# Held-row phase of the routed expert layer: respacing the Scalar and GpSimd split pieces and fetching the Scalar engine's routing scales half a row ahead

A Trainium2 kernel in raw Bass, reviewed for correctness before it was run.

## The reference

~~~python
import jax, jax.numpy as jnp
from jax import lax
import numpy as np
D_MODEL = 1024
BATCH = 1
SEQ = 256
DEPTH = 1
D_MIX = D_MODEL
D_CONV = D_MIX // 2
D_ATTN = D_MIX - D_CONV
CONV_WIDTH = 3
ATTN_HEADS = 8
HEAD_DIM = D_ATTN // ATTN_HEADS
MOBA_BLOCK = 256
MOBA_TOPK = 3
Q_CHUNK = 128
D_PROJ = 3 * D_CONV + 3 * D_ATTN
PEER_HEADS = 8
PEER_NKEYS = 128
PEER_N = PEER_NKEYS * PEER_NKEYS
PEER_DKEY = 256
PEER_TOPK = 16
PEER_CHUNK = 128
EPS = 1e-6
NEG = -1e30
kernel_name = "hymba_conv_moba_peer_block"
def rmsnorm(x, g):
    xf = x.astype(jnp.float32)
    y = xf * lax.rsqrt(jnp.mean(xf * xf, axis=-1, keepdims=True) + EPS)
    return (y * g.astype(jnp.float32)).astype(x.dtype)
def short_conv_mixer(b_gate, c_gate, h, conv_w):
    u = c_gate * h
    y = lax.conv_general_dilated(
        u, conv_w[:, None, :].astype(u.dtype), window_strides=(1,),
        padding=[(CONV_WIDTH - 1, 0)], dimension_numbers=("NWC", "WIO", "NWC"),
        feature_group_count=D_CONV)
    return b_gate * y
def moba_attention(q, k, v):
    b_, s_, h_, hd = q.shape
    nb = -(-s_ // MOBA_BLOCK)
    pad = nb * MOBA_BLOCK - s_
    kp = jnp.pad(k, ((0, 0), (0, pad), (0, 0), (0, 0)))
    vp = jnp.pad(v, ((0, 0), (0, pad), (0, 0), (0, 0)))
    kb = kp.reshape(b_, nb, MOBA_BLOCK, h_, hd).transpose(0, 3, 1, 2, 4)
    vb = vp.reshape(b_, nb, MOBA_BLOCK, h_, hd).transpose(0, 3, 1, 2, 4)
    k_mean = jnp.mean(kb.astype(jnp.float32), axis=3)
    qh = q.transpose(0, 2, 1, 3)
    gate = jnp.einsum("bhsd,bhnd->bhsn", qh.astype(jnp.float32), k_mean)
    own = jnp.arange(s_, dtype=jnp.int32) // MOBA_BLOCK
    past = jnp.arange(nb, dtype=jnp.int32)[None, :] < own[:, None]
    gate = jnp.where(past[None, None], gate, NEG)
    k_sel = min(MOBA_TOPK, nb)
    _, sel = lax.top_k(gate, k_sel)
    valid = sel < own[None, None, :, None]
    nc = s_ // Q_CHUNK
    q_c = qh.reshape(b_, h_, nc, Q_CHUNK, hd).transpose(0, 2, 1, 3, 4).reshape(b_ * nc, h_, Q_CHUNK, hd)
    sel_c = sel.reshape(b_, h_, nc, Q_CHUNK, k_sel).transpose(0, 2, 1, 3, 4).reshape(b_ * nc, h_, Q_CHUNK, k_sel)
    val_c = valid.reshape(b_, h_, nc, Q_CHUNK, k_sel).transpose(0, 2, 1, 3, 4).reshape(b_ * nc, h_, Q_CHUNK, k_sel)
    b_idx = jnp.repeat(jnp.arange(b_, dtype=jnp.int32), nc)
    c_idx = jnp.tile(jnp.arange(nc, dtype=jnp.int32), b_)
    scale = 1.0 / math_sqrt(hd)
    def step(args):
        qc, selc, validc, bi, ci = args
        kbb = kb[bi]
        vbb = vb[bi]
        k_g = jax.vmap(lambda kh, sh: kh[sh])(kbb, selc)
        v_g = jax.vmap(lambda vh, sh: vh[sh])(vbb, selc)
        q_pos = ci * Q_CHUNK + jnp.arange(Q_CHUNK, dtype=jnp.int32)
        own_b = (ci * Q_CHUNK) // MOBA_BLOCK
        k_own = lax.dynamic_index_in_dim(kbb, own_b, axis=1, keepdims=False)
        v_own = lax.dynamic_index_in_dim(vbb, own_b, axis=1, keepdims=False)
        s_sel = jnp.einsum("hqd,hqkjd->hqkj", qc, k_g).astype(jnp.float32) * scale
        s_sel = jnp.where(validc[..., None], s_sel, NEG).reshape(h_, Q_CHUNK, k_sel * MOBA_BLOCK)
        s_own = jnp.einsum("hqd,hjd->hqj", qc, k_own).astype(jnp.float32) * scale
        k_pos = own_b * MOBA_BLOCK + jnp.arange(MOBA_BLOCK, dtype=jnp.int32)
        s_own = jnp.where(k_pos[None, None, :] <= q_pos[None, :, None], s_own, NEG)
        p = jax.nn.softmax(jnp.concatenate([s_sel, s_own], axis=-1), axis=-1)
        p_sel = p[..., : k_sel * MOBA_BLOCK].reshape(h_, Q_CHUNK, k_sel, MOBA_BLOCK).astype(v.dtype)
        p_own = p[..., k_sel * MOBA_BLOCK:].astype(v.dtype)
        return (jnp.einsum("hqkj,hqkjd->hqd", p_sel, v_g)
                + jnp.einsum("hqj,hjd->hqd", p_own, v_own))
    o = lax.map(step, (q_c, sel_c, val_c, b_idx, c_idx))
    o = o.reshape(b_, nc, h_, Q_CHUNK, hd).transpose(0, 1, 3, 2, 4)
    return o.reshape(b_, s_, h_ * hd)
def math_sqrt(n):
    return float(np.sqrt(n))
def peer_ffn(x, w_query, sub_keys1, sub_keys2, expert_down, expert_up):
    b_, s_, d_ = x.shape
    t = b_ * s_
    half = PEER_DKEY // 2
    def step(xc):
        qry = (xc @ w_query).reshape(PEER_CHUNK, PEER_HEADS, PEER_DKEY)
        s1 = jnp.einsum("chd,hnd->chn", qry[..., :half], sub_keys1).astype(jnp.float32)
        s2 = jnp.einsum("chd,hnd->chn", qry[..., half:], sub_keys2).astype(jnp.float32)
        v1, i1 = lax.top_k(s1, PEER_TOPK)
        v2, i2 = lax.top_k(s2, PEER_TOPK)
        cand = (v1[..., :, None] + v2[..., None, :]).reshape(PEER_CHUNK, PEER_HEADS, PEER_TOPK * PEER_TOPK)
        cidx = (i1[..., :, None] * PEER_NKEYS + i2[..., None, :]).reshape(PEER_CHUNK, PEER_HEADS, PEER_TOPK * PEER_TOPK)
        top_s, pos = lax.top_k(cand, PEER_TOPK)
        eidx = jnp.take_along_axis(cidx, pos, axis=-1)
        g = jax.nn.softmax(top_s, axis=-1).astype(xc.dtype)
        u = expert_down[eidx]
        act = jax.nn.gelu(jnp.einsum("chkd,cd->chk", u, xc), approximate=False)
        vv = expert_up[eidx]
        return jnp.einsum("chk,chkd->cd", g * act, vv)
    out = lax.map(step, x.reshape(t // PEER_CHUNK, PEER_CHUNK, d_))
    return out.reshape(b_, s_, d_)
def setup_inputs(seed: int = 0) -> dict:
    key = jax.random.key(seed)
    ks = jax.random.split(key, 16)
    f32 = jnp.float32
    nrm = lambda k, shape, sc: jax.random.normal(k, shape, f32) * sc
    gain = lambda k, n: 1.0 + 0.02 * jax.random.normal(k, (DEPTH, n), f32)
    return {
        "x": jax.random.normal(ks[0], (BATCH, SEQ, D_MODEL), f32),
        "norm_mix_g": gain(ks[1], D_MODEL),
        "w_in": nrm(ks[2], (DEPTH, D_MODEL, D_PROJ), D_MODEL ** -0.5),
        "conv_w": nrm(ks[3], (DEPTH, CONV_WIDTH, D_CONV), CONV_WIDTH ** -0.5),
        "norm_conv_out_g": gain(ks[4], D_CONV),
        "norm_attn_out_g": gain(ks[5], D_ATTN),
        "w_out": nrm(ks[6], (DEPTH, D_MIX, D_MODEL), D_MIX ** -0.5),
        "norm_ffn_g": gain(ks[7], D_MODEL),
        "peer_w_query": nrm(ks[8], (DEPTH, D_MODEL, PEER_HEADS * PEER_DKEY), D_MODEL ** -0.5),
        "peer_sub_keys1": nrm(ks[9], (DEPTH, PEER_HEADS, PEER_NKEYS, PEER_DKEY // 2), (PEER_DKEY // 2) ** -0.5),
        "peer_sub_keys2": nrm(ks[10], (DEPTH, PEER_HEADS, PEER_NKEYS, PEER_DKEY // 2), (PEER_DKEY // 2) ** -0.5),
        "peer_down": nrm(ks[11], (DEPTH, PEER_N, D_MODEL), D_MODEL ** -0.5),
        "peer_up": nrm(ks[12], (DEPTH, PEER_N, D_MODEL), 0.5),
        "final_norm_g": 1.0 + 0.02 * jax.random.normal(ks[13], (D_MODEL,), f32),
    }
def reference(x, norm_mix_g, w_in, conv_w, norm_conv_out_g, norm_attn_out_g, w_out,
              norm_ffn_g, peer_w_query, peer_sub_keys1, peer_sub_keys2, peer_down,
              peer_up, final_norm_g):
    b_, s_, _ = x.shape
    for l in range(DEPTH):
        h = rmsnorm(x, norm_mix_g[l])
        proj = h @ w_in[l]
        b_gate, c_gate, h_c, q, k, v = jnp.split(
            proj, [D_CONV, 2 * D_CONV, 3 * D_CONV, 3 * D_CONV + D_ATTN, 3 * D_CONV + 2 * D_ATTN], axis=-1)
        y_conv = short_conv_mixer(b_gate, c_gate, h_c, conv_w[l])
        y_attn = moba_attention(q.reshape(b_, s_, ATTN_HEADS, HEAD_DIM),
                                k.reshape(b_, s_, ATTN_HEADS, HEAD_DIM),
                                v.reshape(b_, s_, ATTN_HEADS, HEAD_DIM))
        mixed = jnp.concatenate([rmsnorm(y_conv, norm_conv_out_g[l]),
                                 rmsnorm(y_attn, norm_attn_out_g[l])], axis=-1)
        x = x + mixed @ w_out[l]
        x = x + peer_ffn(rmsnorm(x, norm_ffn_g[l]), peer_w_query[l], peer_sub_keys1[l],
                         peer_sub_keys2[l], peer_down[l], peer_up[l])
    return rmsnorm(x, final_norm_g)
_drawn_inputs = setup_inputs
def setup_inputs(seed=0):
    import zlib
    import numpy as np
    out = dict(_drawn_inputs(seed))
    spreads = {}
    factors = {}
    for name, (base, spread) in spreads.items():
        noise = np.random.default_rng([zlib.crc32(name.encode()), seed]).standard_normal(out[name].shape)
        drawn = base * np.exp(spread * noise) if base else spread * noise
        out[name] = __import__('jax').numpy.asarray(drawn.astype(out[name].dtype))
    for name, factor in factors.items():
        out[name] = (out[name] * factor).astype(out[name].dtype)
    return out
~~~

## The kernel before

This version passed the check below.

Parts that the change does not touch are left out, as marked.

~~~python
import concourse.bass as bass
from concourse import mybir
from contextlib import ExitStack
P = 128
T = 256
TT = T // P
D = 1024
KC = D // P
HEADS, HD = 8, 64
NKEYS = 128
PH, TOPK = 8, 16
EPS = 1e-6
NEG = -1e30
LOWEST = -3.4e38
QK0, V0, CONV0, WOUT0, WQ0, DOWN0 = 0, 8, 12, 24, 32, 48
EARLY = 32
HELD = 8
AHEAD = EARLY + HELD
HELD0 = DOWN0 + EARLY
PAIR0 = DOWN0 + AHEAD
PAIRS = NKEYS - AHEAD
UP0 = PAIR0 + 2 * PAIRS
BLOCKS = UP0 + AHEAD
RING = 4
POOL0 = WQ0 + RING
MIXED_LO = UP0 + RING
QUAD = 4
GROUPS = T // QUAD
SPAN = GROUPS // HELD
BY_POOL = QUAD - 2
HIGH_AT = (1, 2)
LOW_AT = (4, 5, 6, 7)
LOOK = 2
(ACT_V, ACT_ROOT_MIXER, ACT_EXP, ACT_PICKED) = range(1, 5)
(X_MIXED, X_MIXED_B, PICKED_SCORES) = range(1, 4)
NORM_X, NORM_X_MIXED, NORM_FINAL = range(3)
SPLIT_X, SPLIT_MIXER, SPLIT_X_MIXED = 0, 4, 12
PE_NORMS, PE_PICKED = range(1, 3)
DVE_PICKED = 62
def split_by_pool(n):
    if CONV0 <= n < WOUT0 or POOL0 <= n < PAIR0:
        return True
    return n < MIXED_LO and n % 2 == 0
POOL_SPLITS = [sum(split_by_pool(m) for m in range(n + 1)) for n in range(BLOCKS)]
def pool_splits(n):
    return POOL_SPLITS[n]
def raw_use(n):
    if n < HELD0:
        return n // RING + 1
    if n < PAIR0:
        return HELD0 // RING + (n - HELD0) // 2 + 1
    return HELD0 // RING + (HELD // 2 if n % RING < 2 else 0) + (n - PAIR0) // RING + 1
def dve_splits(n):
    return n + 1 - POOL_SPLITS[n]
def block_kernel(nc, x, stream, keys, columns, consts, final_g, x_mixed_dram, out):
    f32, f32r, u32, bf16 = mybir.dt.float32, mybir.dt.float32r, mybir.dt.uint32, mybir.dt.bfloat16
    ALU, ACT, AX = mybir.AluOpType, mybir.ActivationFunctionType, mybir.AxisListType
    ctx = ExitStack()
    with ctx:
        def sb(name, shape, dt=f32):
            return ctx.enter_context(nc.sbuf_tensor(name, shape, dt))
        def sem(name):
            return ctx.enter_context(nc.semaphore(name))
        big = sb("big", [P, NKEYS * T])
        experts = big[:, :].rearrange("p (i t) -> p i t", t=T)
        raw = sb("raw", [P, RING, D])
        hi = sb("hi", [P, RING, D], f32r)
        lo = sb("lo", [P, RING, D], f32r)
        act_hi = sb("act_hi", [P, KC, T], f32r)
        act_lo = sb("act_lo", [P, KC, T], f32r)
        gelu_ring = sb("gelu_ring", [P, 2, T])
        w_hi = sb("w_hi", [P, 2, T], f32r)
        w_lo = sb("w_lo", [P, 2, T], f32r)
        picked_T = sb("picked_T", [P, 2, T])
        picked_i = sb("picked_i", [P, T], bf16)
        iota_quad = sb("iota_quad", [P, NKEYS, QUAD], bf16)
        hot_i = sb("hot_i", [P, RING, NKEYS, QUAD], bf16)
        ident = sb("ident", [P, P])
        iota = sb("iota", [P, P])
# ... lines 80 to 126 left out
        x_again = view(20 * T, TT, D)
        hot_w = raw[:, 2:4, :].rearrange("p a (b u n) -> p (a b) u n", b=2, u=QUAD)
        hot_j = [w.rearrange("p a (u n) -> p (a u) n", n=NKEYS) for w in (w_hi[:, :, :], w_lo[:, :, :])]
        hot_j += [hi[:, 2, b * QUAD * NKEYS:(b + 1) * QUAD * NKEYS].rearrange("p (u n) -> p u n", n=NKEYS)
                  for b in range(2)]
        root, rstd, eps = stats[:, 2:4], stats[:, 4:6], stats[:, 48:49]
# ... lines 133 to 137 left out
        gate_sum = stats[:, 24:40]
        scales = stats[:, 6:6 + 2 * SPAN * (QUAD - BY_POOL)].rearrange("p (a g u) -> p a g u", g=SPAN, u=QUAD - BY_POOL)
        g_mix, g_out, g_ffn = cols[:, 0:8], cols[:, 8:16], cols[:, 16:24]
        conv_w = cols[:, 24:36].rearrange("p (c w) -> p c w", w=3)
        acc = ctx.enter_context(nc.psum_tensor("acc", [P, 4, 512], f32))
        front = ctx.enter_context(nc.psum_tensor("front", [P, 4, 512], f32))
# ... lines 144 to 146 left out
        def held_view(r, b):
            return acc[:, :, :].rearrange("p a n -> p (a n)")[:, bass.ds(r * T + b * HELD // 2 * T, T)]
        def mixer_hi(c):
            return w_hi[:, c, :] if c < 2 else act_hi[:, c, :]
        def mixer_lo(c):
            return w_lo[:, c, :] if c < 2 else act_lo[:, c, :]
        routed = [bank[:, :] for bank in work + proj]
        x_spilled = sem("x_spilled")
# ... lines 155 to 198 left out
        hot_weighted = sem("hot_weighted")
        scales_ready = sem("scales_ready")
        hot_weighted_act = sem("hot_weighted_act")
        router_ready = sem("router_ready")
# ... lines 203 to 207 left out
        def wait_low(eng, n):
            if split_by_pool(n):
                eng.wait_ge(lo_by_pool, pool_splits(n))
            else:
                eng.wait_ge(lo_by_dve, dve_splits(n))
        def piece(g, groups):
# ... lines 214 to 216 left out
        def _(sp):
            def load(n, s):
                sp.dma_start(raw[:, s, :], stream[bass.ds(n, 1), :, :].rearrange("a p n -> (a p) n")
                             ).then_inc(raw_loaded[s], 16)
            def refill(first, last, waits):
                with sp.Fori(0, (last - first) // RING) as r:
                    for s in range(RING):
                        semaphore, start, step = waits(s)
                        sp.wait_ge(semaphore, r * step + start)
                        load(r * RING + (first + s), s)
            def taking_turns(first):
                def waits(s):
                    n = first - RING + s
                    if s % 2 == 0:
                        return lo_by_pool, pool_splits(n), 2
# ... lines 232 to 252 left out
            rest = BLOCKS - 2 * RING
            def by_dve(first):
                return lambda s: (lo_by_dve, dve_splits(first - RING + s), RING)
            refill(MIXED_LO + RING, rest, by_dve(MIXED_LO + RING))
            sp.wait_ge(w_lo_ready, 28)
# ... lines 258 to 265 left out
        def _(pool):
            def split(n, s):
                pool.wait_ge(hi_ready, n + 1)
                pool.tensor_tensor(lo[:, s, :], raw[:, s, :], hi[:, s, :].bitcast(f32),
                                   ALU.subtract).then_inc(lo_by_pool, 1)
            def every_other(first, last):
                with pool.Fori(0, (last - first) // RING) as r:
                    for s in (0, 2):
                        split(r * RING + (first + s), s)
            def every(first, last):
                with pool.Fori(0, (last - first) // RING) as r:
                    for s in range(RING):
                        split(r * RING + (first + s), s)
            every_other(QK0, CONV0)
            every(CONV0, WOUT0)
# ... lines 281 to 283 left out
            pool.wait_ge(act_step, ACT_PICKED)
            with pool.Fori(0, HELD // RING) as r:
                for b in range(RING):
                    for g in range(SPAN):
                        at = RING * SPAN * r + (b * SPAN + g)
                        pool.wait_ge(hot_ready, at + 1)
                        weight = picked_T[:, 1, bass.ds(at * QUAD, BY_POOL)]
                        pool.tensor_tensor(hot_w[:, g % RING, 0:BY_POOL, :],
                                           hot_i[:, g % RING, :, 0:BY_POOL].rearrange("p n u -> p u n"),
                                           weight.unsqueeze(2).to_broadcast([P, BY_POOL, NKEYS]),
                                           ALU.mult).then_inc(hot_weighted, 1)
                        if g in LOW_AT:
                            if g == LOW_AT[0]:
                                pool.wait_ge(hi_ready, r * RING + (HELD0 + b + 2))
                            s, part = (b + 1) % 2, piece(g, LOW_AT)
                            done = pool.tensor_tensor(lo[:, s, part], raw[:, s, part], hi[:, s, part].bitcast(f32),
                                                      ALU.subtract)
                            if g == LOW_AT[-1]:
                                done.then_inc(lo_by_pool, 1)
            split(PAIR0 + 2, 2)
            every_other(PAIR0 + RING, MIXED_LO)
        @block.scalar
        def _(act):
            def high(n, s, loaded=None):
                act.wait_ge(raw_loaded[s], 16 * raw_use(n) if loaded is None else loaded)
                act.activation(hi[:, s, :], raw[:, s, :], ACT.Copy).then_inc(hi_ready, 1)
            def highs(first, r, s):
                high(None, s, r * 16 + 16 * raw_use(first + s))
            def norm(which, source, scratch, waits):
                for t in range(TT):
# ... lines 314 to 317 left out
                    act.activation(root[:, t:t + 1], sumsq[:, which, t:t + 1], ACT.Sqrt, bias=eps,
                                   scale=1.0 / D).then_inc(root_ready, 1)
            def transposed_high(gains, first):
                for k in range(KC):
                    act.wait_ge(turned, first + k // 2 + 1)
                    done = act.activation(act_hi[:, k, :], acc_view(k), ACT.Copy, scale=gains[:, k:k + 1])
                    if k % 2:
                        done.then_inc(act_high, 1)
# ... lines 326 to 338 left out
            with act.Fori(0, (V0 - QK0) // RING) as r:
                for s in range(RING):
                    act.wait_ge(block_used, r * RING + (s + 1))
                    act.activation(qk_T[:, bass.ds(r * RING + s, 1), :], proj[s % 2][:, 0:T].unsqueeze(1),
                                   ACT.Copy).then_inc(proj_taken, 1)
                    highs(RING, r, s)
            for n in range(V0, CONV0):
                act.wait_ge(block_used, n + 1)
                if n == CONV0 - 1:
                    act.activation(v_sb, acc[:, 0:2, :], ACT.Copy).then_inc(act_step, 1)
                high(n + RING, n % RING)
            def mixer_high(c):
                if c < 4:
                    act.wait_ge(conv_taken, 2 * c + 2)
                act.activation(mixer_hi(c), mixer_T[:, c, :], ACT.Copy, scale=g_out[:, c:c + 1]).then_inc(act_high, 1)
            for st in range(WOUT0 - CONV0):
                n, c = CONV0 + st, st // 3
                act.wait_ge(block_used, n + 1)
                if st % 3 == 0:
                    if c >= 2:
                        act.wait_ge(conv_taken, 2 * (c - 2) + 1)
                    act.activation(c_gate[:, c % 2, :], proj[n % 2][:, 0:T], ACT.Copy).then_inc(proj_taken, 1)
                if 2 <= st < HEADS + 2:
                    h = st - 2
                    act.wait_ge(turned_ready, h + 1)
                    if h >= 2:
                        act.wait_ge(head_ready, h - 1)
                    act.activation(probs_T[:, h % 2, :], acc[:, 2 + h % 2, 0:384], ACT.Copy
                                   ).then_inc(turned_taken, 1)
                if st < HEADS:
# ... lines 369 to 374 left out
                    act.activation(probs[:, b, P:384], masked[:, b, P:384], ACT.Exp,
                                   bias=neg_max[:, b, 1:2], accum_out=prob_sum[:, b, 1:2]
                                   ).then_inc(exp_ready, 1)
                if 3 <= st < HEADS + 3 and st % 2 == 0:
                    h = st - 3
                    act.wait_ge(head_ready, h + 1)
                    act.activation(mixer_T[:, 4 + h // 2, :], acc[:, (h // 2) % 2, 0:T], ACT.Copy)
                    act.activation(mixer_sq[:, 4 + h // 2, :], acc[:, (h // 2) % 2, 0:T], ACT.Square
                                   ).then_inc(heads_taken, 1)
# ... lines 384 to 401 left out
            act.dma_start(x_mixed_dram.rearrange("(t p) n -> p t n", p=P), x_mixed).then_inc(x_spilled, 16)
            transposed_high(g_ffn, KC // 2)
            act.wait_ge(block_used, WQ0)
            high(WQ0 + RING - 1, RING - 1)
            def key_scores_out(q):
                for t in range(TT):
                    act.wait_ge(key_scores, TT * q + t + 1)
                    act.activation(scores[:, t, 4 * q:4 * q + 4, :],
                                   work[t][:, :].rearrange("p (h n) -> p h n", n=NKEYS),
                                   ACT.Copy).then_inc(key_scores_taken, 1)
            for k in range(DOWN0 - WQ0):
                act.wait_ge(block_used, WQ0 + k + 1)
                act.activation(query_T[:, k, :], proj[k % 2][:, 0:T], ACT.Copy).then_inc(proj_taken, 1)
                high(WQ0 + k + RING, k % RING)
                if k >= 6 and k % 4 == 2:
                    key_scores_out((k - 6) // 4)
            key_scores_out(3)
            act.preload_act_table(ACT.Gelu)
            with act.Fori(0, EARLY // RING - 1) as r:
                for s in range(RING):
                    act.wait_ge(block_used, r * RING + (DOWN0 + s + 1))
                    act.activation(experts[:, bass.ds(r * RING + s, 1), :], proj[s % 2][:, 0:T].unsqueeze(1),
                                   ACT.Gelu).then_inc(proj_taken, 1)
                    highs(DOWN0 + RING, r, s)
            for s in range(RING):
                i = EARLY - RING + s
                act.wait_ge(block_used, DOWN0 + i + 1)
                act.activation(experts[:, i, :], proj[s % 2][:, 0:T], ACT.Gelu).then_inc(proj_taken, 1)
                if s == 0:
                    high(HELD0, 0)
                    act.wait_ge(dve_ready, PICKED_SCORES)
                    act.activation(picked[:, 2], picked[:, 2], ACT.Exp).then_inc(act_step, 1)
                    act.preload_act_table(ACT.Gelu)
                if s == RING - 2:
                    act.wait_ge(pe_step, PE_PICKED)
                    act.activation(picked_i[:, :], work[0][:, 0:T], ACT.Copy)
                    act.activation(picked_T[:, 0, :], work[0][:, T:2 * T], ACT.Copy)
                    act.activation(picked_T[:, 1, :], work[1][:, 0:T], ACT.Copy).then_inc(act_step, 1)
            act.wait_ge(x_spilled, 16)
            def weight(g, s, scale):
                act.wait_ge(hot_ready, g + 1)
                for u in range(BY_POOL, QUAD):
                    done = act.activation(hot_w[:, s, u, :], hot_i[:, s, :, u], ACT.Copy,
                                          scale=scale[:, u - BY_POOL:u - BY_POOL + 1])
                done.then_inc(hot_weighted_act, 1)
            def held_row(r, b, last=False):
                count = SPAN - LOOK if last else SPAN
                ahead = picked_T[:, 1, bass.ds(r * (2 * SPAN * QUAD) + (b * SPAN + LOOK) * QUAD, count * QUAD)]
                act.activation(scales[:, b, 0:count], ahead.rearrange("p (g u) -> p g u", u=QUAD)[:, :, BY_POOL:QUAD],
                               ACT.Copy).then_inc(scales_ready, 1)
                act.wait_ge(scales_ready, r * 2 + (b + 1))
                for g in range(SPAN):
                    at = r * (2 * SPAN) + (b * SPAN + g)
                    if g in HIGH_AT:
                        slot, part = (b + 1) % 2, piece(g, HIGH_AT)
                        if g == HIGH_AT[0]:
                            act.wait_ge(raw_loaded[slot], r * 16 + 16 * raw_use(HELD0 + b + 1))
                        done = act.activation(hi[:, slot, part], raw[:, slot, part], ACT.Copy)
                        if g == HIGH_AT[-1]:
                            done.then_inc(hi_ready, 1)
                    if g < count:
                        weight(at + LOOK, (g + LOOK) % RING, scales[:, b, g, :])
                    act.wait_ge(router_ready, at + 1)
                    act.activation(experts[:, EARLY:NKEYS, bass.ds(at * QUAD, QUAD)]
                                   .rearrange("p i u -> p u i"),
                                   routed[g % RING].rearrange("p (u i) -> p u i", i=NKEYS)[:, :, EARLY:NKEYS],
                                   ACT.Copy).then_inc(router_act, 1)
                act.wait_ge(block_used, r * 2 + (HELD0 + b + 1))
                act.activation(held_view(r, b), held_view(r, b), ACT.Gelu).then_inc(proj_taken, 1)
            for g in range(LOOK):
                weight(g, g, picked_T[:, 1, g * QUAD + BY_POOL:g * QUAD + QUAD])
            with act.Fori(0, HELD // 2 - 1) as r:
                for b in range(2):
                    held_row(r, b)
            held_row(HELD // 2 - 1, 0)
            held_row(HELD // 2 - 1, 1, True)
            high(PAIR0 + 1, 1)
            def weight_high(m, b, ready):
                act.wait_ge(w_ready, ready)
                act.activation(w_hi[:, b, :].unsqueeze(1), experts[:, m, :], ACT.Copy).then_inc(w_hi_ready, 1)
            for b in range(2):
                weight_high(slice(b, b + 1), b, b + 1)
            for s in (2, 3):
                high(PAIR0 + s, s)
            with act.Fori(0, PAIRS // 2) as r:
                for b in range(2):
                    act.wait_ge(block_used, r * 4 + (PAIR0 + 2 * b + 1))
                    act.wait_ge(w_ready, r * 2 + (AHEAD + b - 1))
                    act.activation(gelu_ring[:, b, :], proj[b][:, 0:T], ACT.Gelu).then_inc(proj_taken, 1)
                    highs(PAIR0 + RING, r, 2 * b)
                    act.wait_ge(block_used, r * 4 + (PAIR0 + 2 * b + 2))
                    weight_high(bass.ds(r * 2 + (b + 2), 1), b, r * 2 + (b + 3))
                    highs(PAIR0 + RING, r, 2 * b + 1)
            with act.Fori(0, AHEAD // RING - 1) as r:
                for s in range(RING):
                    act.wait_ge(block_used, r * RING + (UP0 + s + 1))
                    weight_high(bass.ds(r * RING + (PAIRS + s + 2), 1), s % 2, r * RING + (PAIRS + s + 3))
                    highs(UP0 + RING, r, s)
            for s in range(2):
                m = NKEYS - 2 + s
                act.wait_ge(block_used, BLOCKS - RING + s + 1)
                weight_high(slice(m, m + 1), s, m + 1)
            act.preload_act_table(ACT.Sqrt)
            norm(NORM_FINAL, lambda t: acc[:, 2 * t:2 * t + 2, :].rearrange("p a n -> p (a n)"),
                 lambda t: final_sq[t], [(total_ready, t + 1) for t in range(TT)])
        @block.vector
        def _(dve):
            chain = [0]
            def link(done):
                chain[0] += 1
                done.then_inc(dve_step, 1)
                dve.wait_ge(dve_step, chain[0])
            def low(n, s):
                dve.wait_ge(hi_ready, n + 1)
                dve.tensor_tensor(lo[:, s, :], raw[:, s, :], hi[:, s, :].bitcast(f32),
                                  ALU.subtract).then_inc(lo_by_dve, 1)
            def scaled(which, source):
                for t in range(TT):
                    dve.wait_ge(root_ready, TT * which + t + 1)
                    link(dve.reciprocal(rstd[:, t:t + 1], root[:, t:t + 1]))
                    dve.tensor_scalar(x_scaled[:, t, :], source[:, t, :], rstd[:, t:t + 1], None,
                                      ALU.mult).then_inc(scaled_ready, 1)
            def transposed_low(gains, first):
                for k in range(KC):
                    dve.wait_ge(act_high, first + k // 2 + 1)
                    done = dve.scalar_tensor_tensor(act_lo[:, k, :], acc_view(k), gains[:, k:k + 1],
                                                    act_hi[:, k, :].bitcast(f32), ALU.mult, ALU.subtract)
# ... lines 529 to 543 left out
            for st in range(WOUT0 - CONV0 + 1):
# ... lines 545 to 571 left out
                if st < HEADS:
# ... lines 573 to 576 left out
                    link(dve.scalar_tensor_tensor(masked[:, b, :], work[b][:, 0:384], float(HD) ** -0.5,
                                                  mask, ALU.mult, ALU.add))
                    dve.reduce_max(neg_max[:, b, 0:1], masked[:, b, 0:P], AX.X, negate=True)
                    dve.reduce_max(neg_max[:, b, 1:2], masked[:, b, P:384], AX.X, negate=True
                                   ).then_inc(masked_ready, 1)
                if n + RING >= WOUT0 and n % 2:
                    low(n + RING, n % RING)
                if st >= WOUT0 - CONV0 - 2:
# ... lines 585 to 605 left out
            for t in range(TT):
                if t == TT - 1:
                    dve.wait_ge(block_used, WQ0)
                else:
                    dve.wait_ge(tile_projected, t + 1)
                normed(t, 1, front, x_mixed).then_inc(dve_ready, 1)
# ... lines 612 to 619 left out
            def top16(values, left, best, at, rows):
                first = [step(dve.max(best[:, h, 0:8], values[:, h, :])) for h in range(rows)]
                for h in range(rows):
                    dve.wait_ge(topk_step, first[h])
                    step(dve.max_index(at[:, h, 0:8], best[:, h, 0:8], values[:, h, :]))
                rest = []
# ... lines 626 to 631 left out
                for h in range(rows):
                    dve.wait_ge(topk_step, second[h])
                    last = step(dve.max_index(at[:, h, 8:16], best[:, h, 8:16], left[:, h, :]))
                dve.wait_ge(topk_step, last)
            for q in range(4):
                for t in range(TT):
# ... lines 638 to 673 left out
            def hots(g, s):
                group = bass.ds(g * QUAD, QUAD)
                dve.tensor_tensor(hot_j[s], iota[:, :].unsqueeze(1).to_broadcast([P, QUAD, NKEYS]),
                                  picked_T[:, 0, group].unsqueeze(2).to_broadcast([P, QUAD, NKEYS]), ALU.is_equal)
                dve.tensor_tensor(hot_i[:, s], iota_quad[:, :, :],
                                  picked_i[:, group].unsqueeze(1).to_broadcast([P, NKEYS, QUAD]),
                                  ALU.is_equal).then_inc(hot_ready, 1)
            def rows_in_place(g, s):
                dve.wait_ge(router_act, g + 1)
                rows = experts[:, 0:EARLY, bass.ds(g * QUAD, QUAD)].rearrange("p i u -> p u i")
                return dve.tensor_tensor(rows, routed[s].rearrange("p (u i) -> p u i", i=NKEYS)[:, :, 0:EARLY],
                                         rows, ALU.mult)
            link(dve.tensor_copy(iota_quad[:, :, :], iota[:, :].unsqueeze(2).to_broadcast([P, NKEYS, QUAD])))
            dve.wait_ge(act_step, ACT_PICKED)
            dve.wait_ge(lo_by_pool, pool_splits(HELD0 - 1))
# ... lines 689 to 703 left out
            held = acc[:, :, :].rearrange("p a n -> p (a n)").rearrange("p (b r t) -> p b r t", b=2, t=T)
            dve.tensor_tensor(rows, held, rows, ALU.mult).then_inc(w_ready, HELD)
            low(PAIR0 + 1, 1)
            for b in range(2):
                weight_low(slice(b, b + 1), b, b + 1)
            low(PAIR0 + 3, 3)
            with dve.Fori(0, PAIRS // 2) as r:
                for b in range(2):
                    dve.wait_ge(proj_taken, r * 2 + (28 + AHEAD + b + 1))
                    row = experts[:, bass.ds(r * 2 + (AHEAD + b), 1), :]
                    dve.tensor_tensor(row, row, gelu_ring[:, b, :].unsqueeze(1), ALU.mult).then_inc(w_ready, 1)
                    weight_low(bass.ds(r * 2 + (b + 2), 1), b, r * 2 + (b + 3))
                    low(r * RING + (PAIR0 + RING + 2 * b + 1), 2 * b + 1)
            with dve.Fori(0, AHEAD // RING - 1) as r:
                for s in range(RING):
                    weight_low(bass.ds(r * RING + (PAIRS + s + 2), 1), s % 2, r * RING + (PAIRS + s + 3))
                    low(r * RING + (UP0 + RING + s), s)
            for s in range(2):
# ... lines 722 to 730 left out
        def _(pe):
            def rows_product(s, target, split=None):
                for k in range(KC):
                    if split is not None and k % 2 == 0:
                        pe.wait_ge(act_split, split + k // 2 + 1)
                    part = slice(k * P, (k + 1) * P)
                    pe.matmul(target, hi[:, s, part], act_hi[:, k, :], start=(k == 0), stop=False)
                    pe.matmul(target, hi[:, s, part], act_lo[:, k, :], start=False, stop=False)
                    done = pe.matmul(target, lo[:, s, part], act_hi[:, k, :], start=False, stop=(k == KC - 1))
                return done
            def token_product(left_hi, left_lo, right, target, width, start, stop, tiles=range(TT)):
                for t in tiles:
                    part = slice(t * P, (t + 1) * P)
                    for left, rights in ((left_hi, (hi, lo)), (left_lo, (hi,))):
                        for r in rights:
                            for half in range(width):
                                done = pe.matmul(target(t, half), left[:, part], right(r, half),
                                                 start=start and left is left_hi and r is hi,
                                                 stop=stop and left is left_lo)
                return done
            def transposes(which):
                for t in range(TT):
                    pe.wait_ge(scaled_ready, TT * which + t + 1)
                    for k in range(KC):
                        done = pe.transpose(acc_view(k)[:, t * P:(t + 1) * P],
                                            x_scaled[:, t, k * P:(k + 1) * P], ident[:, :])
                        if t == TT - 1 and k % 2:
                            done.then_inc(turned, 1)
            pe.wait_ge(ident_loaded, 16)
            transposes(NORM_X)
            for n in range(QK0, V0):
                wait_low(pe, n)
                if n >= 2:
                    pe.wait_ge(proj_taken, n - 1)
                rows_product(n % RING, proj[n % 2][:, 0:T], SPLIT_X if n == 0 else None).then_inc(block_used, 1)
            for n in range(V0, CONV0):
                wait_low(pe, n)
# ... lines 768 to 774 left out
            for st in range(WOUT0 - CONV0):
                n, c = CONV0 + st, st // 3
                wait_low(pe, n)
                if st >= 2:
                    before = st - 2
                    if before % 3 == 0:
                        pe.wait_ge(proj_taken, 8 + before // 3 + 1)
                    else:
                        pe.wait_ge(conv_taken, 2 * (before // 3) + before % 3)
                else:
                    pe.wait_ge(proj_taken, 8)
                rows_product(n % RING, proj[n % 2][:, 0:T]).then_inc(block_used, 1)
                if st < HEADS:
# ... lines 788 to 790 left out
                    q, k = qk_T[rows, st // 2, :], qk_T[rows, 4 + st // 2, :]
                    pe.matmul(work[st % 2][:, 0:P], q[:, 0:P], k[:, 0:P], start=True, stop=True)
                    pe.matmul(work[st % 2][:, P:384], q[:, P:T], k, start=True, stop=True
                              ).then_inc(scores_ready, 1)
                if 2 <= st < HEADS + 2:
# ... lines 796 to 803 left out
                if 3 <= st < HEADS + 3:
                    h = st - 3
                    pe.wait_ge(turned_taken, h + 1)
                    if h == 0:
                        pe.wait_ge(act_step, ACT_V)
                    if h >= 4 and h % 2 == 0:
                        pe.wait_ge(heads_taken, h // 2 - 1)
                    rows = slice(HD * (h % 2), HD * (h % 2) + HD)
                    target = acc[rows, (h // 2) % 2, :]
                    vh = v_sb[:, :, h * HD:(h + 1) * HD]
                    pe.matmul(target[:, 0:P], vh[:, 0, :], probs_T[:, h % 2, 0:P], start=True, stop=True)
                    pe.matmul(target[:, P:T], vh[:, 0, :], probs_T[:, h % 2, P:2 * P], start=True, stop=False)
                    pe.matmul(target[:, P:T], vh[:, 1, :], probs_T[:, h % 2, 2 * P:384], start=False,
                              stop=True).then_inc(head_ready, 1)
            def mixer_sums():
                pe.wait_ge(consts_loaded, 32)
                pe.wait_ge(sums_ready, 1)
                for half in range(2):
                    for t in range(TT):
                        at = half * TT + t
                        done = pe.matmul(work[0][:, at:at + 1], square_sums[:, half, t * P:(t + 1) * P],
                                         ones[:, 0:1], start=True, stop=True)
                done.then_inc(pe_step, 1)
            pe.wait_ge(heads_taken, 4)
            for n in range(WOUT0, WQ0):
# ... lines 829 to 831 left out
                if c == 4:
                    pe.wait_ge(act_step, ACT_ROOT_MIXER)
                banks = front if c >= 4 else acc
                for t in range(TT):
                    done = token_product(mixer_hi(c), mixer_lo(c),
                                         lambda r, half: r[:, s, half * 512:(half + 1) * 512],
                                         lambda t, half: banks[:, 2 * t + half, :], 2, c % 4 == 0, c % 4 == 3, [t])
                    if c == KC - 1 and t < TT - 1:
                        done.then_inc(tile_projected, 1)
                done.then_inc(block_used, 1)
# ... lines 842 to 844 left out
            def key_products(q):
                pe.wait_ge(proj_taken, 12 + 4 * q + 4)
                for t in range(TT):
                    if q:
                        pe.wait_ge(key_scores_taken, TT * (q - 1) + t + 1)
                    for h in range(4):
                        row = 4 * q + h
                        done = pe.matmul(work[t][:, h * NKEYS:(h + 1) * NKEYS],
                                         query_T[:, row, t * P:(t + 1) * P], keys_sb[:, row, :],
                                         start=True, stop=True)
                    done.then_inc(key_scores, 1)
            pe.wait_ge(keys_loaded, 16)
            for k in range(DOWN0 - WQ0):
                wait_low(pe, WQ0 + k)
                pe.wait_ge(proj_taken, 12 + k - 1)
                rows_product(k % RING, proj[k % 2][:, 0:T], SPLIT_X_MIXED if k == 0 else None
                             ).then_inc(block_used, 1)
                if k >= 5 and k % 4 == 1:
                    key_products((k - 5) // 4)
            key_products(3)
# ... lines 865 to 869 left out
            for s in range(RING):
# ... lines 871 to 879 left out
                rows_product(s, proj[s % 2][:, 0:T]).then_inc(block_used, 1)
            with pe.Fori(0, HELD // RING) as r:
                for b in range(RING):
                    for g in range(SPAN):
                        if g == 0:
                            pe.wait_ge(lo_by_pool, r * RING + pool_splits(HELD0 + b))
                            pe.wait_ge(proj_taken, r * RING + (28 + EARLY + b - 1))
                        part, row = slice(g * P, (g + 1) * P), held_view(r * 2 + b // 2, b % 2)
                        pe.matmul(row, hi[:, b % 2, part], act_hi[:, g, :], start=(g == 0), stop=False)
                        pe.matmul(row, hi[:, b % 2, part], act_lo[:, g, :], start=False, stop=False)
                        done = pe.matmul(row, lo[:, b % 2, part], act_hi[:, g, :], start=False,
# ... lines 891 to 893 left out
                        s = g % RING
                        pe.wait_ge(hot_weighted, RING * SPAN * r + (b * SPAN + g + 1))
                        pe.wait_ge(hot_weighted_act, RING * SPAN * r + (b * SPAN + g + 1))
                        for u in range(QUAD):
                            done = pe.matmul(routed[s][:, u * NKEYS:(u + 1) * NKEYS],
                                             hot_j[s][:, u, :].bitcast(f32), hot_w[:, s, u, :],
                                             start=True, stop=True)
                        done.then_inc(router_ready, 1)
            def up(s, b, stop=False, tiles=range(TT), start=False):
                return token_product(w_hi[:, b, :], w_lo[:, b, :],
                                     lambda r, half: r[:, s, half * 512:(half + 1) * 512],
                                     lambda t, half: acc[:, 2 * t + half, :], 2, start, stop, tiles)
            pe.wait_ge(w_ready, EARLY)
            def pair(r, b, first=False):
                pe.wait_ge(lo_by_pool, r * 2 + pool_splits(PAIR0 + 2 * b))
                pe.wait_ge(proj_taken, r * 2 + (28 + AHEAD + b - 1))
# ... lines 910 to 912 left out
                if first:
                    pe.wait_ge(w_ready, AHEAD)
                up(2 * b + 1, b, start=first).then_inc(block_used, 1)
            pair(0, 0, True)
            pair(0, 1)
# ... lines 918 to 934 left out
            for s in range(RING):
# ... lines 936 to 939 left out
                else:
                    for t in range(TT):
                        up(s, s % 2, True, [t]).then_inc(total_ready, 1)
def columns_of(w, first, count):
    part = w[:, first:first + count * P].reshape(KC, P, count, P)
    return part.transpose(2, 1, 0, 3).reshape(count, P, D)
def kernel(x, norm_mix_g, w_in, conv_w, norm_conv_out_g, norm_attn_out_g, w_out, norm_ffn_g, peer_w_query,
# ... lines 947 to 976 left out
    consts = np.concatenate([np.eye(P), np.tile(n, (P, 1)), future, np.zeros((P, P)), future, np.ones((P, P))],
# ... lines 978 to 983 left out
    args = [nc.dram_tensor(f"in_{k}", a.shape, mybir.dt.from_np(a.dtype), kind="ExternalInput").ap()
            for k, a in arrays.items()]
    args.append(nc.dram_tensor("x_mixed_dram", (T, D), mybir.dt.float32, kind="Internal").ap())
    args.append(nc.dram_tensor("out_x", (T, D), mybir.dt.float32, kind="ExternalOutput").ap())
# ... lines 988 to 991 left out
~~~

## The change

While the eight held expert rows are computed, the Scalar engine copies the routing weights of each row into `scales` and at once waits on its own completion. The change moves that copy into the middle of the preceding row, with the first one issued ahead of the loop, so that the wait on `scales_ready` is already met when a row begins. It also spreads the two high-part copies over groups 2 and 4 and does the low-part subtraction in two larger pieces at groups 6 and 7. The arithmetic is meant to stay the same, with fewer stalls on the Scalar and GpSimd queues.

~~~diff
--- before.py
+++ after.py
@@ -27,10 +27,10 @@
 QUAD = 4
 GROUPS = T // QUAD
 SPAN = GROUPS // HELD
 BY_POOL = QUAD - 2
-HIGH_AT = (1, 2)
-LOW_AT = (4, 5, 6, 7)
+HIGH_AT = (2, 4)
+LOW_AT = (6, 7)
 LOOK = 2
 (ACT_V, ACT_ROOT_MIXER, ACT_EXP, ACT_PICKED) = range(1, 5)
 (X_MIXED, X_MIXED_B, PICKED_SCORES) = range(1, 4)
 NORM_X, NORM_X_MIXED, NORM_FINAL = range(3)
@@ -443,13 +443,14 @@
                 for u in range(BY_POOL, QUAD):
                     done = act.activation(hot_w[:, s, u, :], hot_i[:, s, :, u], ACT.Copy,
                                           scale=scale[:, u - BY_POOL:u - BY_POOL + 1])
                 done.then_inc(hot_weighted_act, 1)
-            def held_row(r, b, last=False):
-                count = SPAN - LOOK if last else SPAN
-                ahead = picked_T[:, 1, bass.ds(r * (2 * SPAN * QUAD) + (b * SPAN + LOOK) * QUAD, count * QUAD)]
-                act.activation(scales[:, b, 0:count], ahead.rearrange("p (g u) -> p g u", u=QUAD)[:, :, BY_POOL:QUAD],
-                               ACT.Copy).then_inc(scales_ready, 1)
+            def take_scales(r, b, count):
+                first = r * (2 * SPAN * QUAD) + (b * SPAN + LOOK) * QUAD
+                ahead = picked_T[:, 1, bass.ds(first, count * QUAD)].rearrange("p (g u) -> p g u", u=QUAD)
+                act.activation(scales[:, b % 2, 0:count], ahead[:, :, BY_POOL:QUAD], ACT.Copy
+                               ).then_inc(scales_ready, 1)
+            def held_row(r, b, count=SPAN, next_count=SPAN):
                 act.wait_ge(scales_ready, r * 2 + (b + 1))
                 for g in range(SPAN):
                     at = r * (2 * SPAN) + (b * SPAN + g)
                     if g in HIGH_AT:
@@ -458,8 +459,10 @@
                             act.wait_ge(raw_loaded[slot], r * 16 + 16 * raw_use(HELD0 + b + 1))
                         done = act.activation(hi[:, slot, part], raw[:, slot, part], ACT.Copy)
                         if g == HIGH_AT[-1]:
                             done.then_inc(hi_ready, 1)
+                    if g == SPAN // 2 and next_count:
+                        take_scales(r, b + 1, next_count)
                     if g < count:
                         weight(at + LOOK, (g + LOOK) % RING, scales[:, b, g, :])
                     act.wait_ge(router_ready, at + 1)
                     act.activation(experts[:, EARLY:NKEYS, bass.ds(at * QUAD, QUAD)]
@@ -467,15 +470,16 @@
                                    routed[g % RING].rearrange("p (u i) -> p u i", i=NKEYS)[:, :, EARLY:NKEYS],
                                    ACT.Copy).then_inc(router_act, 1)
                 act.wait_ge(block_used, r * 2 + (HELD0 + b + 1))
                 act.activation(held_view(r, b), held_view(r, b), ACT.Gelu).then_inc(proj_taken, 1)
+            take_scales(0, 0, SPAN)
             for g in range(LOOK):
                 weight(g, g, picked_T[:, 1, g * QUAD + BY_POOL:g * QUAD + QUAD])
             with act.Fori(0, HELD // 2 - 1) as r:
                 for b in range(2):
                     held_row(r, b)
-            held_row(HELD // 2 - 1, 0)
-            held_row(HELD // 2 - 1, 1, True)
+            held_row(HELD // 2 - 1, 0, SPAN, SPAN - LOOK)
+            held_row(HELD // 2 - 1, 1, SPAN - LOOK, 0)
             high(PAIR0 + 1, 1)
             def weight_high(m, b, ready):
                 act.wait_ge(w_ready, ready)
                 act.activation(w_hi[:, b, :].unsqueeze(1), experts[:, m, :], ACT.Copy).then_inc(w_hi_ready, 1)
~~~

## The check

The check is the build for the chip, then a run in the instruction-level simulator with its race detector on. The run must end, and the outputs must be finite and agree with the reference within bounds. The ways it can end:

A. it passes
B. a data race: two accesses to the same memory (SBUF, PSUM or DRAM) that nothing orders, a PSUM bank conflict among them
C. a semaphore race: a wait that different increments can meet, or an increment or clear that is not ordered with a wait and can change what the wait sees
D. deadlock or hang: instructions wait on each other for ever, whether the build finds the cycle, the simulator stops, or the run times out
E. NaN or inf turns up in an output or on the way
F. wrong values: finite, but they differ from the reference by more than the check allows
G. a read of memory that was never written or still holds another tile's data, or an access out of bounds
H. the build refuses the kernel: no space, an operand or instruction that the hardware rules do not allow, or a check of the builder such as low-precision accumulation
I. the chip stops the program with an error

## The review, before the run

**Counts of `scales_ready`.** The prologue `take_scales(0, 0, SPAN)` gives 1. Rows 0 to 6 each add one at `g == SPAN // 2`, and row 7 passes `next_count` 0, so the total is 8. Row k waits for `r * 2 + (b + 1)` = k+1, issued in row k-1. Safe.

**Indices.** `first = r * 64 + (b * 8 + 2) * 4`. The largest start inside the Fori is r=2, b=2: 128+72=200, ending at 232. Row 7 starts at 192+40=232 and takes 24 columns, ending at 256. `b % 2` maps b=2 to half 0, which row 0 of the next trip reads. Safe.

**Overwriting `scales`.** Row b writes half (b+1)%2 at g=4. Row b-1 last read that half for group 1 of row b. That weight incremented `hot_weighted_act`, PE waited for it before `router_ready`, and ACT waited for that `router_ready` at g=1. Ordered.

**Overlap in `stats`.** `scales` covers columns 6:38 and `gate_sum` 24:40. The prologue write touches 6:22 only. Half 1 is written in row 0, well after the gates were normalised and transposed. Safe as far as the shown lines go.

**High and low pieces.** ACT finishes hi at g=4, giving `hi_ready` = HELD0+4r+b+2, which is what GpSimd awaits at g=6. The old hi and lo contents were released by the `block_used` wait ending the previous row. For row 7 this gives 89 = PAIR0+1, as before.

ACT reaches g=4 needing only groups through 3 routed and hot vectors through 5. GpSimd supplies its share of those before stopping at g=6, so no cycle appears. `lo_by_pool` still rises once per row.

`piece` is hidden. It must use the position in the tuple; `g - groups[0]` would send g=4 to columns 1024:1536. Indexing by position is the likelier form.

**The prologue read of `picked_T`.** This is the place that deserves the least trust. ACT itself writes the source at s=2 of the last early loop: `act.activation(picked_T[:, 1, :], work[1][:, 0:T], ACT.Copy).then_inc(act_step, 1)`.

ACT then waits for `block_used` 80, runs one Gelu, waits for `x_spilled`, and now issues `take_scales(0, 0, SPAN)`. That call reads `picked_T[:, 1, 8:40]`.

Neither wait proves that the copy is complete. `x_spilled` belongs to a much older DMA. Block 79 on PE, by the visible pattern, needs `proj_taken` 58. That count is reached at s=1, before the copy. `act_step` at ACT_PICKED is awaited by DVE and by GpSimd, never by ACT here.

Before the change, the first scales copy followed two `weight` calls. Each begins with `act.wait_ge(hot_ready, g + 1)`, and DVE raises `hot_ready` only after `dve.wait_ge(act_step, ACT_PICKED)`. That round trip ordered the write before the read. The new line stands ahead of it.

Queue order on one engine is not enough. The Trainium skill (VectorE: DVE Perf Modes) says that a same-engine read after write is not made safe by the drain and reports stale reads on the chip, including a ScalarE accumulator used as the next scale. The kernel follows that rule elsewhere: `scales_ready` is raised and awaited by ACT alone, `link` waits on DVE's own step, and `top16` waits on `first[h]` across several intervening instructions.

One intervening Gelu may make the chip and the simulated values come out right. A detector that wants a semaphore edge still sees an unordered write and read of `picked_T`. The mid-row copies are safe, since `hot_ready` has been awaited by then. A wait on `act_step` for ACT_PICKED before the prologue copy would close the gap.

**Numerics.** The same values go through the same operations. No dtype or PSUM bank changes.

Chances: A 19%, B 70%, C 2%, D 3%, E 1%, F 2%, G 1%, H 2%, I 0%.

Forecast: B.

## The result

The version failed with a data race.

~~~text
RaceCondition: Single-core race (core 0)
READ(picked_T) without proper synchronization with prior op WRITE(picked_T) which is Activation instruction #227, but this READ is only synchronized with Activation instructions through #223.
Prior Instruction I-1409 : ACT Activation out=[dt.float32@picked_T_set+256:[[512, 128], [1, 256]]] in=[dt.float32@front_set+512:[[2048, 128], [1, 256]], 0, 1, 0] func=ActivationFunctionType.Copy  update:S[act_step]++1
Current Instruction I-1413 : ACT Activation wait:S[x_spilled]>=16 out=[dt.float32@stats_set+6:[[60, 128], [1, 16]]] in=[dt.float32@picked_T_set+266:[[512, 128], [4, 8], [1, 2]], 0, 1, 0] func=ActivationFunctionType.Copy  update:S[scales_ready]++1
~~~

## The repair

A later version passed the same check. Against the failing version:

~~~diff
--- before.py
+++ after.py
@@ -465,21 +465,21 @@
                     if g < count:
                         weight(at + LOOK, (g + LOOK) % RING, scales[:, b, g, :])
                     act.wait_ge(router_ready, at + 1)
                     act.activation(experts[:, EARLY:NKEYS, bass.ds(at * QUAD, QUAD)]
                                    .rearrange("p i u -> p u i"),
                                    routed[g % RING].rearrange("p (u i) -> p u i", i=NKEYS)[:, :, EARLY:NKEYS],
                                    ACT.Copy).then_inc(router_act, 1)
                 act.wait_ge(block_used, r * 2 + (HELD0 + b + 1))
                 act.activation(held_view(r, b), held_view(r, b), ACT.Gelu).then_inc(proj_taken, 1)
-            take_scales(0, 0, SPAN)
             for g in range(LOOK):
                 weight(g, g, picked_T[:, 1, g * QUAD + BY_POOL:g * QUAD + QUAD])
+            take_scales(0, 0, SPAN)
             with act.Fori(0, HELD // 2 - 1) as r:
                 for b in range(2):
                     held_row(r, b)
             held_row(HELD // 2 - 1, 0, SPAN, SPAN - LOOK)
             held_row(HELD // 2 - 1, 1, SPAN - LOOK, 0)
             high(PAIR0 + 1, 1)
             def weight_high(m, b, ready):
                 act.wait_ge(w_ready, ready)
                 act.activation(w_hi[:, b, :].unsqueeze(1), experts[:, m, :], ACT.Copy).then_inc(w_hi_ready, 1)
~~~

## Why

The fault is the position of one added call. `take_scales(0, 0, SPAN)` stands ahead of the two `weight` calls that open the held-row phase.

The call reads the routing weights. With r=0 and b=0, `first` is (0 + 2) * 4 = 8, and the slice `BY_POOL:QUAD` starts two columns later. Row 1 of `picked_T` starts at element 256, so the read starts at 256 + 10 = 266. The message shows exactly this: `picked_T_set+266:[[512, 128], [4, 8], [1, 2]]`, written to `stats_set+6`, with `update:S[scales_ready]++1`.

The Scalar engine wrote those weights shortly before, at s=2 of the last early loop: `act.activation(picked_T[:, 1, :], work[1][:, 0:T], ACT.Copy).then_inc(act_step, 1)`. This is the prior write in the message, at `picked_T_set+256`, with `update:S[act_step]++1`.

Two Scalar waits lie between write and read, and neither proves the copy complete.
- `act.wait_ge(x_spilled, 16)` reports a DMA issued much earlier.
- The s=3 wait asks `block_used` for 80, the last early block. By the visible pattern of waits (`28 + EARLY + b - 1` for held blocks), that block waits for `proj_taken` 28 + 31 - 1 = 58. The Gelu of i=29, at s=1, raises that count.

The number #223 fits this. Counting back from #227 through the printed activations, #226 is the copy to `picked_T[:, 0, :]`, #225 is `picked_i`, #224 is the Gelu at s=2 and #223 is the Gelu at s=1. This assumes one number per printed activation. The Scalar engine's knowledge of its own progress thus stops four activations short of the write.

Before the change, the first copy into `scales` came after the loop over `LOOK`. Each `weight` begins with `act.wait_ge(hot_ready, g + 1)`. The Vector engine raises `hot_ready` in `hots`, past `dve.wait_ge(act_step, ACT_PICKED)`. ACT_PICKED is 4, and the copy of `picked_T[:, 1, :]` makes the fourth `act_step` increment. Waiting for `hot_ready` therefore carries the completion of the copy back to the Scalar engine.

The repair moves that one line below the loop and changes nothing else. It is a cure, because the read now stands behind a real chain: copy, `act_step`, Vector wait, `hot_ready`, Scalar wait. The `weight` calls read the same row as their scale and are covered by their own wait. The cost is that row 0 meets `act.wait_ge(scales_ready, ...)` directly after its copy. The seven later copies keep their head start.

The rest of the change has nothing to do with the failure. The new `HIGH_AT` and `LOW_AT`, the mid-row `take_scales`, the `b % 2` halves and the new counts all stand unaltered in the version that passed.

The evidence does not settle whether any value would have come out stale, since the detector stopped the run. A wait on `act_step` for ACT_PICKED before the early call should also order it (not run).

## On a chip

Not settled: the page "VectorE: DVE Perf Modes" reports stale same-engine reads after writes, a ScalarE accumulator read as the next scale among them, but for directly consecutive instructions, and for Vector instructions it found one intervening op enough. Here a Gelu activation stands between write and read, so harm is possible in principle and looks unlikely; nothing shown measures this case.

## The review in hindsight

The review named the cause and chose the right letter. The deciding step was to ask what each Scalar wait between write and read proves: "Neither wait proves that the copy is complete." It worked out that the last early block needs `proj_taken` 58, "reached at s=1, before the copy", and this agrees with the #223 of the message. It then found the lost edge, that the `hot_ready` wait inside `weight` had ordered the old copy and that "The new line stands ahead of it."

It also did not take queue order on one engine as sufficient, and pointed to the kernel's own self-waits as evidence of the rule. Its open suspicion about `piece` is closed by the passing version, which keeps the same tuples. Its proposed wait on `act_step` differs from the repair that ran, which restored the old order instead.

## What to carry to other kernels

When an instruction is hoisted to hide its latency, list the waits it used to stand behind and ask which of its operands each one ordered. A wait written for another buffer may be the only edge that covers this one. Outside TensorE, a compute producer on the same engine still needs a completion edge: follow the semaphores back and see which of the engine's own instructions they prove finished.
